# A change to a kernel

A Trainium2 kernel in Tile. Each change is traced through the code before it is run; then its result is given, and at the end why.

## The inputs

From the reference program:

~~~python
D_MODEL = 1024
BATCH = 1
SEQ = 512
DEPTH = 2
D_MIX = D_MODEL
D_POOL = D_MIX // 2
D_SGU = D_MIX // 2
POOL_WINDOWS = (2, 4, 8, 16)
N_POOL_GROUPS = len(POOL_WINDOWS)
POOL_GROUP_DIM = D_POOL // N_POOL_GROUPS
CHUNK = 128
SGU_HEADS = 4
SGU_HEAD_DIM = D_SGU // SGU_HEADS
D_IN = D_POOL + 2 * D_SGU
D_FF = 2816
CONV_WIDTH = 3
N_MOD = 6
DEEPNORM_ALPHA = (2.0 * DEPTH) ** 0.25
DEEPNORM_BETA = (8.0 * DEPTH) ** -0.25
LN_EPS = 1e-5
kernel_name = "hybrid_pool_sgu_convffn_deepnorm_adaln"
_first_inputs = setup_inputs
_narrow_inputs = setup_inputs
~~~

The reference program's inputs, by name, type and shape:

~~~text
x: float32 [1, 512, 1024]
c: float32 [1, 1024]
ada_w: float32 [2, 1024, 6144]
ada_b: float32 [2, 6144]
w_in: float32 [2, 1024, 1536]
pool_w: float32 [2, 4, 128, 128]
pool_scale: float32 [2, 512]
sgu_ln_g: float32 [2, 512]
sgu_ln_b: float32 [2, 512]
sgu_w: float32 [2, 4, 128, 128]
sgu_b: float32 [2, 4, 128]
w_out: float32 [2, 1024, 1024]
ln1_g: float32 [2, 1024]
ln1_b: float32 [2, 1024]
w_up: float32 [2, 1024, 5632]
conv_w: float32 [2, 3, 2816]
conv_b: float32 [2, 2816]
w_down: float32 [2, 2816, 1024]
ln2_g: float32 [2, 1024]
ln2_b: float32 [2, 1024]
~~~

## The kernel

This version passes the check below.

~~~python
from contextlib import ExitStack
import concourse.bass as bass
import concourse.tile as tile
from concourse import mybir
from concourse.masks import make_identity
from concourse._compat import with_exitstack
F32 = mybir.dt.float32
F32R = mybir.dt.float32r
AF = mybir.ActivationFunctionType
ALU = mybir.AluOpType
PSUM = bass.MemoryType.PSUM
P = 128
L = 2
D = 1024
S = 512
KD = D // P
NCH = S // P
DFF = 2816
NFF = DFF // P
HALF = 512
WINDOWS = (2, 4, 8, 16)
ALPHA = (2.0 * L) ** 0.25
EPS = 1e-5
FIRST = ((8, 0), (1,), (9, 2), (3,), (10,), (4,), (11,), (5,))
N_UNITS, N_RAW, N_ADA, N_SPLIT = 29, 4, 3, 6
AHEAD, N_IDLE = 2, (3, 16)
LENT = 12
MIX_FILL, OUT_FILL = (8, 4, 3, 1, 1, 1), (1, 2, 2, 1)
STAGES = ((0, 12), (12, 22))
C_ADAB, C_G1, C_B1, C_G2, C_B2 = 0, 48, 56, 64, 72
C_CW, C_CB, C_PS = 80, 80 + 3 * NFF, 80 + 4 * NFF
N_COLS = C_PS + 4
@with_exitstack
def trunk(ctx: ExitStack, tc: tile.TileContext, a: dict, out: bass.AP):
    nc = tc.nc
    V, G, A, T = nc.vector, nc.gpsimd, nc.scalar, nc.tensor
    const = ctx.enter_context(tc.tile_pool(name="const", bufs=1))
    units = ctx.enter_context(tc.tile_pool(name="units", bufs=N_UNITS))
    wraw = ctx.enter_context(tc.tile_pool(name="wraw", bufs=N_RAW))
    wsplit = ctx.enter_context(tc.tile_pool(name="wsplit", bufs=N_SPLIT))
    hpool = ctx.enter_context(tc.tile_pool(name="hpool", bufs=4))
    rows = ctx.enter_context(tc.tile_pool(name="rows", bufs=2))
    small = ctx.enter_context(tc.tile_pool(name="small", bufs=4))
    psum = ctx.enter_context(tc.tile_pool(name="psum", bufs=8, space=PSUM))
    ctx.enter_context(tc.manual_schedule())
    def unit(name, dt=F32):
        return units.tile([P, HALF], dt, tag="unit", name=name)
    def bank(name):
        return psum.tile([P, HALF], F32, tag="bank", name=name)
    def halves(hf):
        return slice(hf * HALF, (hf + 1) * HALF)
    def load(src, name, f=slice(0, 1024)):
        raw = wraw.tile([P, 1024], F32, tag="raw", name=f"raw_{name}")
        nc.sync.dma_start(raw[:, f], src[:, f])
        return raw
    araw = [const.tile([P, D], F32, name=f"ada{i}") for i in range(N_ADA)]
    xr = [const.tile([P, D], F32, name=f"xr{c}") for c in range(NCH)]
    lent = xr + [rows.tile([P, D], F32, tag="nrow", name=f"lent{i}") for i in range(2)]
    ada_free = araw + lent
    def among(t, ts):
        return any(t is x for x in ts)
    def load_ada(at, own=False):
        raw = next(t for t in ada_free if not own or among(t, araw))
        ada_free[:] = [t for t in ada_free if t is not raw]
        nc.sync.dma_start(raw, a["ada_w"][at])
        return raw
    class Parts:
        def renew(self, name):
            self.tiles = [hpool.tile([P, 4, S], F32R, tag="h", name=f"{name}{i}") for i in range(2)]
        def __getitem__(self, at):
            _, k, t = at
            if isinstance(k, slice):
                return self.tiles[k.start // 4][:, :, t]
            return self.tiles[k // 4][:, k % 4, t]
    hh, hl = Parts(), Parts()
    hh.renew("hh_0")
    hl.renew("hl_0")
    c_in = const.tile([P, KD], F32, name="c_in")
    nc.sync.dma_start(c_in, a["c"])
    cols = [const.tile([P, N_COLS], F32, name=f"cols{l}") for l in range(L)]
    rcnt = const.tile([P, 16], F32, name="rcnt")
    ident = const.tile([P, P], F32, name="ident")
    make_identity(nc, ident)
    c_th = const.tile([P, KD], F32, name="c_th")
    A.activation(c_th, c_in, AF.Tanh, scale=0.5)
    ident_r = const.tile([P, P], F32R, name="ident_r")
    V.tensor_copy(ident_r, ident)
    ones = const.tile([P, P], F32, name="ones")
    V.memset(ones, 1.0)
    V.scalar_tensor_tensor(c_th, c_th, 1.0, c_in, op0=ALU.add, op1=ALU.mult)
    c2 = const.tile([P, D], F32, name="c2")
    def spread(to, col, second=A.copy):
        for hf in range(2):
            ps = bank("spread")
            for j in range(4):
                k = 4 * hf + j
                T.transpose(ps[:, j * P : (j + 1) * P], col[:, k : k + 1].to_broadcast([P, P]), ident)
            (second if hf else A.copy)(to[:, halves(hf)], ps)
    idle = bank("idle")
    def idle_mms(n):
        for i in range(n):
            T.matmul(idle, ident_r, ident_r.unsqueeze(1).to_broadcast([P, 4, P]), start=True, stop=True)
    idle_mms(N_IDLE[0])
    spread(c2, c_th, V.tensor_copy)
    idle_mms(N_IDLE[1])
    neg_half = const.tile([P, 1], F32, name="neg_half")
    V.memset(neg_half, -0.5)
    sgc, sbc = [const.tile([P, L, 4], F32, name=n) for n in ("sgc", "sbc")]
    modc = [const.tile([P, 48], F32, name=f"modc{l}") for l in range(L)]
    order = []
    for l in range(L):
        w_in = (0, 1, 2, 3, 8, 9, 10, 11) if l else [i for f in FIRST for i in f]
        order += [("w_in", (l, i)) for i in (*w_in, *(i for i in range(4, 8) if i not in w_in))]
        order += [("w_out", (l, hf, i)) for hf in range(2) for i in range(4)]
        for j0, j1 in STAGES:
            order += [("w_up", (l, j, gv)) for j in range(j0, j1) for gv in range(2)]
            order += [("w_down", (l, hf, i)) for hf in range(2) for i in range(j0 // 2, j1 // 2)]
    raws, ready = [], []
    count = {"load": 0, "split": 0, "live": 0, "ahead": 0}
    def wload(n=1):
        for _ in range(n):
            i = count["load"]
            if i < len(order):
                name, at = order[i]
                raws.append(load(a[name][at], f"{name}{i}", slice(0, 1024) if i else halves(0)))
                count["load"] += 1
    def wsplit_next(in_units, defer):
        i = count["split"]
        if i == count["load"]:
            wload()
        raw = raws.pop(0)
        parts = []
        for hf in range(2):
            if in_units:
                src = raw[:, halves(hf)]
                hi, lo = unit(f"whi{i}_{hf}", F32R), unit(f"wlo{i}_{hf}", F32R)
                parts.append((hi, lo, 4 * hf))
            else:
                src = raw
                hi = wsplit.tile([P, 1024], F32R, tag="whi", name=f"whi{i}")
                lo = wsplit.tile([P, 1024], F32R, tag="wlo", name=f"wlo{i}")
                parts = [(hi, lo, 0), (hi, lo, 0)]
            def split(f, lo=lo, src=src, hi=hi):
                A.copy(hi[:, f], src[:, f])
                def lower():
                    V.tensor_tensor(lo[:, f], src[:, f], hi[:, f].bitcast(F32), op=ALU.subtract)
                if defer is None:
                    lower()
                else:
                    defer.append(lower)
            if i:
                split(slice(0, src.shape[-1]))
            else:
                split(halves(0))
                defer.append(lambda: split(halves(1)))
            if not in_units:
                break
        def at(k, n=1):
            hi, lo, k0 = parts[k // 4]
            w = slice((k - k0) * P, (k - k0 + n) * P)
            return hi[:, w], lo[:, w]
        count["split"] += 1
        count["live"] += not in_units
        ready.append((at, in_units))
    def refill(n=1, defer=None, in_units=False):
        for _ in range(n):
            if count["split"] < len(order) and (in_units or count["live"] < N_SPLIT):
                wsplit_next(in_units, defer)
                while count["load"] < min(len(order), count["split"] + count["ahead"]):
                    wload()
    def get():
        assert ready, count
        return ready.pop(0)
    def free(w):
        count["live"] -= not w[1]
    def mm3(ps, w, x, start, stop):
        T.matmul(ps, w[0], x[0], start=start, stop=False)
        T.matmul(ps, w[0], x[1], start=False, stop=False)
        T.matmul(ps, w[1], x[0], start=False, stop=stop)
    def mix_loads(l):
        tiles = [unit(f"{n}{l}") for n in ("poolw", "wst", "sb")]
        nc.sync.dma_start(tiles[0], a["pool_w"][l])
        nc.sync.dma_start(tiles[1], a["sgu_w"][l])
        nc.sync.dma_start(tiles[2], a["sgu_b"][l : l + 1, :].partition_broadcast(P))
        return tiles
    def first_mix_loads():
        tiles = mix_loads(0)
        with nc.allow_non_contiguous_dma(reason="columns of the gating norm"):
            for t, n in ((sgc, "sgu_ln_g"), (sbc, "sgu_ln_b")):
                for i in range(L):
                    nc.sync.dma_start(t[:, i, :], a[n][i].rearrange("(h d) -> d h", h=4))
        nc.sync.dma_start(cols[1], a["cols"][1])
        return tiles
    ada = [(0, v) for v in (2, 4, 3, 5)] + [(1, v) for v in (1, 0, 2, 4, 3, 5)]
    ada = [(l, v, n) for l, v in ada for n in range(KD)]
    ada_raw, ada_due, gates = [], [], {}
    ada_at = {"load": 0, "step": 0}
    def ada_sum(l, v, n, raw):
        o = 8 * v + n
        V.scalar_tensor_tensor(
            raw, raw, 0.5, c2, op0=ALU.mult, op1=ALU.mult, accum_out=modc[l][:, o : o + 1]
        )
        ada_free.append(raw)
    def ada_load(keep=0, most=9):
        for _ in range(most):
            i = ada_at["load"]
            own = i >= (24 if mixed else LENT)
            if i >= len(ada) or sum(1 for t in ada_free if not own or among(t, araw)) <= keep:
                return
            ada_raw.append(load_ada(ada[i], own))
            ada_at["load"] += 1
    mixed = []
    def hand_over():
        for c in range(NCH):
            nc.sync.dma_start(xr[c], a["x"][c * P : (c + 1) * P, :])
        mixed.append(True)
        ada_free[:] = [t for t in ada_free if among(t, araw)]
        for i in range(4):
            t = hpool.tile([P, 4, S], F32, tag="h", name=f"lent_h{i}").rearrange("p a b -> p (a b)")
            ada_free.extend([t[:, :D], t[:, D:]])
    def ada_flush(now=False):
        for due in ada_due:
            due[0] += 1
        while ada_due and (now or ada_due[0][0] >= 2):
            _, l, v = ada_due.pop(0)
            gates[l, v] = rows.tile([P, D], F32, tag="gate", name=f"gate{l}_{v}")
            spread(gates[l, v], modc[l][:, 8 * v : 8 * v + 8])
    def pump(n=1, upto=None):
        for _ in range(n):
            i = ada_at["step"]
            if i >= len(ada) or (upto is not None and ada[i][:2] not in upto):
                return
            ada_load(1)
            l, v, n_ = ada[i]
            ada_sum(l, v, n_, ada_raw.pop(0))
            if n_ == KD - 1:
                o = slice(8 * v, 8 * v + 8)
                V.tensor_tensor(modc[l][:, o], modc[l][:, o], cols[l][:, C_ADAB + 8 * v : C_ADAB + 8 * v + 8], op=ALU.add)
                if v in (2, 5):
                    ada_due.append([0, l, v])
            ada_at["step"] += 1
    def weave(gens, side=()):
        gens, side = list(gens), list(side)
        while gens or side:
            gens = [g for g in gens if next(g, 0) is None]
            if side:
                side.pop(0)()
    def affine_cols(l, sub, g, b):
        o = 24 * sub
        t_, s_ = modc[l][:, o : o + 8], modc[l][:, o + 8 : o + 16]
        ca = const.tile([P, KD], F32, name=f"A{l}_{sub}")
        cb = const.tile([P, KD], F32, name=f"B{l}_{sub}")
        V.tensor_scalar(ca, s_, 1.0, None, op0=ALU.add)
        V.tensor_tensor(cb, ca, b, op=ALU.mult)
        V.tensor_tensor(cb, cb, t_, op=ALU.add)
        V.tensor_tensor(ca, ca, g, op=ALU.mult)
        return ca, cb
    def rstd_of(st, name):
        mv = small.tile([P, 2], F32, tag="mv", name=f"mv_{name}")
        V.bn_aggr(mv, st)
        rs = small.tile([P, 1], F32, tag="rs", name=f"rs_{name}")
        V.tensor_scalar(rs, mv[:, 1:2], EPS, None, op0=ALU.add)
        G.tensor_tensor(rs, rs, neg_half, op=ALU.pow)
        return mv, rs
    def affine_norm(t, mv, rs, g, b, pieces=1, after=None):
        V.scalar_tensor_tensor(t, t, mv[:, 0:1], g, op0=ALU.subtract, op1=ALU.mult)
        n = t.shape[-1] // pieces
        for f in (slice(i * n, (i + 1) * n) for i in range(pieces)):
            V.scalar_tensor_tensor(t[:, f], t[:, f], rs, b[:, f], op0=ALU.mult, op1=ALU.add)
            if after:
                after(f)
    def residual(ps, c, hf, gate, f=slice(0, HALF), scale=None):
        t = unit(f"res{c}_{hf}")
        x = xr[c][:, halves(hf)][:, f]
        V.tensor_tensor(t[:, f], ps[:, f], gate[:, halves(hf)][:, f], op=ALU.mult)
        if scale is None:
            V.tensor_tensor(x, t[:, f], x, op=ALU.add)
        else:
            V.scalar_tensor_tensor(x, x, scale, t[:, f], op0=ALU.mult, op1=ALU.add)
    def turn(c, tag):
        ps = [bank(f"tr_{tag}{c}_{hf}") for hf in range(2)]
        for k in range(KD):
            T.transpose(ps[k // 4][:, (k % 4) * P : (k % 4 + 1) * P], xr[c][:, k * P : (k + 1) * P], ident)
        return ps
    def modulate(c, ps, tag, AB):
        ca, cb = AB
        cs = slice(c * P, (c + 1) * P)
        for hf in range(2):
            ks = slice(4 * hf, 4 * hf + 4)
            tmp = unit(f"ht_{tag}{c}_{hf}")
            for j in range(4):
                k, w = 4 * hf + j, slice(j * P, (j + 1) * P)
                A.activation(tmp[:, w], ps[hf][:, w], AF.Identity, bias=cb[:, k : k + 1], scale=ca[:, k : k + 1])
            t3 = tmp.rearrange("p (j t) -> p j t", j=4)
            A.copy(hh[:, ks, cs], t3)
            V.tensor_tensor(hl[:, ks, cs], t3, hh[:, ks, cs].bitcast(F32), op=ALU.subtract)
            yield
    later = []
    def next_residuals(grow, brow):
        for c in range(NCH):
            for row, op in ((grow, ALU.mult), (brow, ALU.add)):
                later.append(lambda c=c, row=row, op=op: V.tensor_tensor(xr[c], xr[c], row, op=op))
    def one_later():
        if later:
            later.pop(0)()
    def norm_rows(l, which):
        g = rows.tile([P, D], F32, tag="nrow", name=f"g{which}{l}")
        b = rows.tile([P, D], F32, tag="nrow", name=f"b{which}{l}")
        for t, n in ((g, "g"), (b, "b")):
            nc.sync.dma_start(t, a[f"ln{which}_{n}"][l : l + 1, :].partition_broadcast(P))
        return g, b
    def scaled(ts):
        for t in ts:
            A.activation(t, t, AF.Copy, scale=ALPHA)
        return ts
    def pair_mms(ps, c, w, act, i, n, f=slice(0, HALF)):
        cs = slice(c * P, (c + 1) * P)
        for j in range(2):
            ah, al = act[i + j]
            wh, wl = (t[:, f] for t in w[0](4 * j, 4))
            T.matmul(ps[:, f], ah[:, cs], wh, start=i + j == 0, stop=False)
            T.matmul(ps[:, f], ah[:, cs], wl, start=False, stop=False)
            T.matmul(ps[:, f], al[:, cs], wh, start=False, stop=i + j == n - 1)
    def project(act, hf, name, after):
        ps = [bank(f"{name}{hf}_{c}") for c in range(NCH)]
        n = len(act)
        for i in range(0, n, 2):
            w = get()
            for c in range(NCH):
                pair_mms(ps[c], c, w, act, i, n)
            free(w)
            ada_flush()
            after(i)
        return ps
    def project_and_norm(act, ps0, gate, tag, AB, scale=None):
        n = len(act)
        ws = [get() for _ in range(n // 2)]
        wload(count["split"] + 4 - count["load"])
        sts = [small.tile([P, 2, 6], F32, tag="st2", name=f"st{tag}{c}") for c in range(NCH)]
        lows = []
        def half(ps, c, hf):
            residual(ps, c, hf, gate, scale=scale)
            V.bn_stats(sts[c][:, hf, :], xr[c][:, halves(hf)])
        def split(n):
            refill(min(n, 4 - len(ready)), lows)
            while lows:
                lows.pop(0)()
        half(ps0[0], 0, 0)
        half(ps0[1], 1, 0)
        for c in range(NCH):
            ps = bank(f"{tag}pj1_{c}")
            for i in range(0, n, 2):
                pair_mms(ps, c, ws[i // 2], act, i, n)
                if c == NCH - 1:
                    free(ws[i // 2])
            if c == NCH - 1:
                split(2)
            before = modulate(c - 1, turn(c - 1, tag), tag, AB) if c else None
            half(ps, c, 1)
            mv, rs = rstd_of(sts[c], f"{tag}{c}")
            if c + 2 < NCH:
                half(ps0[c + 2], c + 2, 0)
            elif c == NCH - 1:
                split(1)
            V.tensor_scalar(xr[c], xr[c], mv[:, 0:1], rs, op0=ALU.subtract, op1=ALU.mult)
            if before:
                weave([before])
            if c == NCH - 1:
                split(4)
    def project_and_end(act, ps0, gate, grow, brow):
        n = len(act)
        ws = [get() for _ in range(n // 2)]
        sts = {}
        def stats(c, q):
            V.bn_stats(sts[c][:, q, :], xr[c][:, q * 256 : (q + 1) * 256])
        def first_half(c):
            sts[c] = small.tile([P, 4, 6], F32, tag="st4", name=f"end{c}")
            residual(ps0[c], c, 0, gate)
        def first_stats(c):
            stats(c, 0)
            stats(c, 1)
        for c in range(NCH):
            first_half(c)
        for c in range(NCH):
            first_stats(c)
        for c in range(NCH):
            parts = TOK if c == NCH - 1 else (slice(0, HALF),)
            for f in parts:
                ps = bank(f"end{c}_{f.start}")
                for i in range(0, n, 2):
                    pair_mms(ps, c, ws[i // 2], act, i, n, f)
                residual(ps, c, 1, gate, f=f)
                for q in range(f.start // 256, f.stop // 256):
                    stats(c, 2 + q)
            mv, rs = rstd_of(sts[c], f"end{c}")
            def store(f):
                nc.sync.dma_start(out[c * P : (c + 1) * P, f], xr[c][:, f])
            affine_norm(xr[c], mv, rs, grow, brow, 2, store)
    TOK = (slice(0, 256), slice(256, S))
    def feature_mms(ps, w, ts_=slice(0, S), ks=range(KD)):
        for k in ks:
            mm3(ps[:, ts_], w[0](k), (hh[:, k, ts_], hl[:, k, ts_]), k == 0, k == KD - 1)
    def after_norm(name, tag, AB):
        tiles = []
        for i in range(4):
            if i == 2:
                last = turn(NCH - 1, tag)
            tiles.append((bank(f"{name}{i}"), get()))
            feature_mms(*tiles[i], TOK[0])
        weave([modulate(NCH - 1, last, tag, AB)])
        refill(2)
        for ps, w in tiles:
            feature_mms(ps, w, TOK[1])
            free(w)
        return [ps for ps, w in tiles]
    A0 = const.tile([P, KD], F32, name="A0_0")
    B0 = const.tile([P, KD], F32, name="B0_0")
    scale_b = const.tile([P, KD], F32, name="scale_b")
    def first_load(k):
        if k >= KD:
            ada_load(1, 4)
            return
        raw = [load_ada((0, 1, k))]
        if k == 0:
            nc.sync.dma_start(cols[0], a["cols"][0])
        raw.append(load_ada((0, 0, k)))
        x = unit(f"xT{k}")
        nc.sync.dma_start(x, a["xT"][k])
        wload(len(FIRST[k]))
        if k == 0:
            nc.sync.dma_start(raws[0][:, halves(1)], a["w_in"][0, FIRST[0][0]][:, halves(1)])
        firsts.append((x, raw))
        if k == 1:
            nc.sync.dma_start(rcnt, a["rcnt"])
    def first_h(k, x, raw):
        o = slice(k, k + 1)
        for v in range(2):
            ada_sum(0, 1 - v, k, raw[v])
            if k > 1 and v == 0:
                first_lo(k - 1)
        if k:
            for to, v, b in ((A0, 8, scale_b), (B0, 0, cols[0][:, C_ADAB : C_ADAB + 8])):
                A.activation(to[:, o], modc[0][:, v + k : v + k + 1], AF.Identity, bias=b[:, o])
        else:
            V.tensor_tensor(A0[:, o], modc[0][:, 8:9], scale_b[:, o], op=ALU.add)
            V.tensor_tensor(B0[:, o], modc[0][:, o], cols[0][:, C_ADAB : C_ADAB + 1], op=ALU.add)
        A.activation(hh[:, k, :], x, AF.Identity, bias=B0[:, o], scale=A0[:, o])
        A.activation(x, x, AF.Identity, bias=B0[:, o], scale=A0[:, o])
    def first_lo(k):
        V.tensor_tensor(hl[:, k, :], firsts[k][0], hh[:, k, :].bitcast(F32), op=ALU.subtract)
    def first_w(k, defer=None):
        for i in FIRST[k]:
            refill(1, defer, in_units=3 < i < 8)
    v_ps = [bank(f"v0_{c}") for c in range(NCH)]
    a_ps, a_w, v_w, u_w, firsts, late = [], [], [], [], [], []
    for k in range(2):
        first_load(k)
    V.tensor_scalar(scale_b, cols[0][:, C_ADAB + 8 : C_ADAB + 16], 1.0, None, op0=ALU.add)
    refill(1, late)
    first_h(0, *firsts[0])
    late.pop(0)()
    second = late.pop(0)
    refill(1, late)
    first_lo(0)
    late.pop(0)()
    second()
    for k in range(KD):
        first_load(k + 2)
        old = len(a_ps)
        for i in FIRST[k]:
            if i >= 8:
                v_w.append(get())
            elif i < 4:
                a_ps.append(bank(f"a0_{i}"))
                a_w.append(get())
            else:
                u_w.append(get())
        if k + 1 < KD:
            first_w(k + 1, late)
            first_h(k + 1, *firsts[k + 1])
            for f in late:
                f()
            late.clear()
        else:
            first_lo(k)
        for ps, w in zip(a_ps[old:], a_w[old:]):
            for i in range(k):
                mm3(ps, w[0](i), (hh[:, i, :], hl[:, i, :]), i == 0, False)
        products = []
        for ps, w in zip(a_ps, a_w):
            wh, wl = w[0](k)
            products.append((ps, wh, wl, hh[:, k, :], hl[:, k, :], False))
        wh, wl = v_w[-1][0](4 * (k % 2), 4)
        for c in range(NCH):
            cs = slice(c * P, (c + 1) * P)
            products.append((v_ps[c], wh, wl, hh[:, k, cs], hl[:, k, cs], True))
        if k == 0:
            products = products[1:] + products[:1]
        for ps, wh, wl, h, _, turned in products:
            for i, w in enumerate((wh, wl)):
                x, y = (h, w) if turned else (w, h)
                T.matmul(ps, x, y, start=k == 0 and i == 0, stop=False)
        for ps, wh, wl, _, h, turned in products:
            x, y = (h, wh) if turned else (wh, h)
            T.matmul(ps, x, y, start=False, stop=k == KD - 1)
        if k % 2:
            free(v_w[-1])
    for w in a_w:
        free(w)
    ready[:0] = u_w
    done = a_ps
    def v_mms(ps, w, k):
        wh, wl = w[0](4 * (k % 2), 4)
        for c in range(NCH):
            cs = slice(c * P, (c + 1) * P)
            T.matmul(ps[c], hh[:, k, cs], wh, start=k == 0, stop=False)
            T.matmul(ps[c], hh[:, k, cs], wl, start=False, stop=False)
            T.matmul(ps[c], hl[:, k, cs], wh, start=False, stop=k == KD - 1)
    count["ahead"] = AHEAD
    wload(2)
    for l in range(L):
        col = cols[l]
        fill = () if l else ((0, 2), (0, 4), (0, 3))
        if l:
            done = after_norm(f"in{l}_", f"n2_{l - 1}_", AB1)
            refill(3)
            poolw, wst, sb = mix_loads(l)
            next_residuals(grow2, brow2)
        at, lows = [], []
        for g in range(4):
            at.append(unit(f"at{g}"))
            A.copy(at[g], done[g])
            if l == 0 and g % 2:
                count["ahead"] = 0
                refill(1, lows)
                count["ahead"] = AHEAD
        mix, pooled = [None] * 8, []
        def pool_group(g):
            w, s = WINDOWS[g], at[g]
            if w == 2:
                n = unit(f"ws{g}")
                V.tensor_tensor(n[:, 1:], s[:, : S - 1], s[:, 1:], op=ALU.subtract)
                V.memset(n[:, :1], 0.0)
                pooled.append(n)
                return
            for i in range(g + 1):
                d = 1 << i
                n = unit(f"ws{g}_{i}")
                V.tensor_tensor(n[:, d:], s[:, d:], s[:, : S - d], op=ALU.add)
                V.tensor_copy(n[:, :d], s[:, :d])
                s = n
            V.scalar_tensor_tensor(s[:, : w - 1], s[:, : w - 1], float(w), rcnt[:, : w - 1], op0=ALU.mult, op1=ALU.mult)
            V.scalar_tensor_tensor(s, at[g], -float(w), s, op0=ALU.mult, op1=ALU.add)
            pooled.append(s)
        psc = small.tile([P, 4], F32, tag="psc", name=f"psc{l}")
        for g in range(4):
            V.tensor_scalar(psc[:, g : g + 1], col[:, C_PS + g : C_PS + g + 1], 1.0 / WINDOWS[g], None, op0=ALU.mult)
        def pool_mix(g):
            ps = bank(f"pm{g}")
            T.matmul(ps, poolw[:, g * P : (g + 1) * P], pooled[g], start=True, stop=True)
            sc = psc[:, g : g + 1]
            mix[g] = unit(f"mh{g}", F32R), unit(f"ml{g}", F32R)
            A.activation(mix[g][0], ps, AF.Copy, scale=sc)
            yield
            V.scalar_tensor_tensor(
                mix[g][1], ps, sc, mix[g][0].bitcast(F32), op0=ALU.mult, op1=ALU.subtract
            )
        vn = []
        def v_norm(c, ps):
            t = unit(f"v{c}")
            vn.append(t)
            nm, ss = [small.tile([P, 1], F32, tag=n, name=f"{n}{l}_{c}") for n in ("vnm", "vss")]
            A.activation(t, ps, AF.Gelu_apprx_tanh, accum_out=nm)
            A.activation(nm, nm, AF.Copy, scale=-1.0 / HALF)
            A.activation(ps, t, AF.Square, bias=nm, accum_out=ss)
            yield
            G.tensor_scalar(ss, ss, 1.0 / HALF, EPS, op0=ALU.mult, op1=ALU.add)
            G.tensor_tensor(ss, ss, neg_half, op=ALU.pow)
            G.tensor_tensor(nm, nm, ss, op=ALU.mult)
            yield
            A.activation(t, t, AF.Identity, bias=nm, scale=ss)
        zb = unit(f"zb{l}")
        def z_bias():
            ps = bank(f"rw{l}")
            T.matmul(ps, ones, wst, start=True, stop=True)
            yield
            for h in range(4):
                o = slice(h * P, (h + 1) * P)
                V.scalar_tensor_tensor(zb[:, o], ps[:, o], sbc[:, l, h : h + 1], sb[:, o], op0=ALU.mult, op1=ALU.add)
        z_ps = []
        def z_mix(h):
            z = unit(f"z{h}")
            V.scalar_tensor_tensor(
                z.rearrange("p (c t) -> p c t", c=NCH),
                z_ps[h].rearrange("p (c t) -> p c t", c=NCH),
                sgc[:, l, h : h + 1],
                zb[:, h * P : (h + 1) * P].unsqueeze(1).to_broadcast([P, NCH, P]),
                op0=ALU.mult,
                op1=ALU.add,
            )
            V.tensor_tensor(z, z, u[h], op=ALU.mult)
            mix[4 + h] = unit(f"mh{4 + h}", F32R), unit(f"ml{4 + h}", F32R)
            A.copy(mix[4 + h][0], z)
            yield
            V.tensor_tensor(mix[4 + h][1], z, mix[4 + h][0].bitcast(F32), op=ALU.subtract)
        def z_mms():
            for h in range(4):
                z_ps.append(bank(f"z{h}"))
                for c in range(NCH):
                    T.matmul(
                        z_ps[h][:, c * P : (c + 1) * P],
                        vn[c][:, h * P : (h + 1) * P],
                        wst[:, h * P : (h + 1) * P],
                        start=True,
                        stop=True,
                    )
        u = []
        def u_tile(i):
            w, ps = get(), bank(f"u{i}")
            feature_mms(ps, w)
            free(w)
            ada_flush()
            u.append(unit(f"u{i}"))
            return ps
        def u_gelu(i, ps):
            A.activation(u[i], ps, AF.Gelu_apprx_tanh)
        def step(gens):
            return [g for g in gens if next(g, 0) is None]
        def lower_triangles():
            w3 = wst.rearrange("p (h t) -> p h t", h=4)
            G.affine_select(
                out=w3, in_=w3, pattern=[[0, 4], [1, P]], compare_op=ALU.is_ge, fill=0.0, base=0, channel_multiplier=-1
            )
        if l:
            lower_triangles()
            v_ps = [bank(f"v{l}_{c}") for c in range(NCH)]
            for k in range(KD):
                if k % 2 == 0:
                    w = get()
                v_mms(v_ps, w, k)
                if k % 2:
                    free(w)
                    pool_group(k // 2)
                    one_later()
                    refill(1)
            weave([v_norm(c, v_ps[c]) for c in range(NCH)])
            for i in range(4):
                ps = u_tile(i)
                refill(1)
                u_gelu(i, ps)
                work = []
                if i == 0:
                    work = [z_bias()]
                if i == 2:
                    z_mms()
                    work = [z_mix(0), z_mix(1), pool_mix(0), pool_mix(1)]
                if i == 3:
                    work = [pool_mix(2), pool_mix(3), z_mix(2), z_mix(3)]
                weave(work)
                one_later()
        else:
            pump(MIX_FILL[0] - 1, fill)
            poolw, wst, sb = first_mix_loads()
            lower_triangles()
            pump(1, fill)
            pool_group(0)
            norms = step([v_norm(c, v_ps[c]) for c in range(NCH)])
            ps = u_tile(0)
            pool_group(1)
            lows.pop(0)()
            pump(MIX_FILL[1], fill)
            norms = step(norms)
            u_gelu(0, ps)
            wload()
            ps = u_tile(1)
            step(norms)
            u_gelu(1, ps)
            pool_group(2)
            lows.pop(0)()
            wload()
            ps = u_tile(2)
            zbias = z_bias()
            next(zbias)
            pms = step([pool_mix(0), pool_mix(1)])
            u_gelu(2, ps)
            pool_group(3)
            next(zbias, 0)
            refill(1)
            ps = u_tile(3)
            hand_over()
            step(pms)
            pump(MIX_FILL[2], fill)
            pms = step([pool_mix(2), pool_mix(3)])
            u_gelu(3, ps)
            refill(1, late)
            z_mms()
            pump(MIX_FILL[3], fill)
            late.pop()()
            step(pms)
            refill(1, late)
            zs = step([z_mix(0), z_mix(1)])
            late.pop()()
            pump(MIX_FILL[4], fill)
            step(zs)
            refill(1, late)
            zs = step([z_mix(2), z_mix(3)])
            late.pop()()
            pump(MIX_FILL[5], fill)
            step(zs)
        def after_out(i):
            refill(1)
            pump(OUT_FILL[i // 2] if l == 0 else 1, fill)
        ps0 = project(mix, 0, f"out{l}_", after_out)
        pump(len(ada), fill)
        ada_flush(True)
        if l == 0:
            hh.renew("hh")
            hl.renew("hl")
        AB = affine_cols(l, 1, col[:, C_G1 : C_G1 + 8], col[:, C_B1 : C_B1 + 8])
        project_and_norm(mix, ps0, gates[l, 2], f"n1_{l}_", AB, None if l else ALPHA)
        grow, brow = norm_rows(l, 1)
        more = l + 1 < L
        for s, (j0, j1) in enumerate(STAGES):
            act = []
            def pair(j, pg, pv):
                y = unit(f"y{j}")
                cw = C_CW + 3 * j
                A.activation(
                    y, pg, AF.Identity, bias=col[:, C_CB + j : C_CB + j + 1], scale=col[:, cw + 2 : cw + 3]
                )
                yield
                V.scalar_tensor_tensor(
                    y[:, 1:], pg[:, : S - 1], col[:, cw + 1 : cw + 2], y[:, 1:], op0=ALU.mult, op1=ALU.add
                )
                V.scalar_tensor_tensor(
                    y[:, 2:], pg[:, : S - 2], col[:, cw : cw + 1], y[:, 2:], op0=ALU.mult, op1=ALU.add
                )
                A.activation(y, y, AF.Gelu_apprx_tanh)
                yield
                V.tensor_tensor(y, y, pv, op=ALU.mult)
                gh, gl = unit(f"gh{j}", F32R), unit(f"gl{j}", F32R)
                A.copy(gh, y)
                yield
                V.tensor_tensor(gl, y, gh.bitcast(F32), op=ALU.subtract)
                act.append((gh, gl))
            fill = ((l, 5), (l + 1, 1), (l + 1, 0)) if s == 0 else ((l + 1, 2), (l + 1, 4), (l + 1, 3))
            side = [refill, lambda: pump(1, fill)]
            j = j0
            if s == 0:
                up = after_norm(f"up{l}_", f"n1_{l}_", AB)
                next_residuals(grow, brow)
                weave([pair(0, *up[:2]), pair(1, *up[2:])], side * 4)
                scaled((grow, brow))
                j = 2
            while j < j1:
                up = []
                for gv in range(2):
                    w = get()
                    up.append(bank(f"up{gv}"))
                    feature_mms(up[gv], w)
                    free(w)
                ada_flush()
                weave([pair(j, *up)], side * 2)
                j += 1
                one_later()
            if s == 1:
                grow2, brow2 = norm_rows(l, 2)
                if more:
                    later.append(lambda: scaled((grow2, brow2)))
            def after_down(i):
                one_later()
                refill(1)
                pump(1, fill)
            ps0 = project(act, 0, f"down{l}_{s}_", after_down)
            pump(len(ada), fill)
            ada_flush(True)
            if s == 0:
                for c in range(NCH):
                    residual(ps0[c], c, 0, gates[l, 5])
                ps1 = project(act, 1, f"down{l}_{s}_", after_down)
                for c in range(NCH):
                    residual(ps1[c], c, 1, gates[l, 5])
        AB1 = affine_cols(l + 1, 0, col[:, C_G2 : C_G2 + 8], col[:, C_B2 : C_B2 + 8]) if more else None
        if more:
            project_and_norm(act, ps0, gates[l, 5], f"n2_{l}_", AB1)
        else:
            project_and_end(act, ps0, gates[l, 5], grow2, brow2)
def _layout(i):
    import numpy as np
    f = {k: np.asarray(v) for k, v in i.items()}
    def col(v):
        return v.reshape(L, -1, P).transpose(0, 2, 1)
    cw = f["conv_w"].reshape(L, 3, NFF, P).transpose(0, 3, 2, 1).reshape(L, P, 3 * NFF)
    cols = [col(f[n]) for n in ("ada_b", "ln1_g", "ln1_b", "ln2_g", "ln2_b")]
    cols += [cw, col(f["conv_b"]), col(f["pool_scale"])]
    w_in = f["w_in"]
    w_au = w_in[:, :, :1024].reshape(L, KD, P, 8, P).transpose(0, 3, 2, 1, 4).reshape(L, 8, P, 1024)
    w_v = w_in[:, :, 1024:].reshape(L, 4, 2, P, HALF).transpose(0, 1, 3, 2, 4).reshape(L, 4, P, 1024)
    def by_half(w):
        n = w.shape[1] // (2 * P)
        return w.reshape(L, n, 2, P, 2, HALF).transpose(0, 4, 1, 3, 2, 5).reshape(L, 2, n, P, 1024)
    t = {
        "x": f["x"][0],
        "xT": f["x"][0].T.reshape(KD, P, S),
        "c": f["c"].reshape(KD, P).T,
        "cols": np.concatenate(cols, axis=2),
        "ada_w": f["ada_w"].reshape(L, D, 6, KD, P).transpose(0, 2, 3, 4, 1),
        "w_in": np.concatenate([w_au, w_v], axis=1),
        "pool_w": f["pool_w"].transpose(0, 2, 1, 3).reshape(L, P, 512),
        "sgu_w": f["sgu_w"].transpose(0, 3, 1, 2).reshape(L, P, 512),
        "sgu_b": f["sgu_b"].reshape(L, 512),
        "sgu_ln_g": f["sgu_ln_g"],
        "sgu_ln_b": f["sgu_ln_b"],
        "w_out": by_half(f["w_out"]),
        "w_up": f["w_up"].reshape(L, KD, P, 2, NFF, P).transpose(0, 4, 3, 2, 1, 5).reshape(L, NFF, 2, P, 1024),
        "w_down": by_half(f["w_down"]),
        "rcnt": np.broadcast_to(1.0 / np.arange(1, 17, dtype=np.float32), (P, 16)),
    }
    for n in ("ln1_g", "ln1_b", "ln2_g", "ln2_b"):
        t[n] = f[n]
    return {k: np.ascontiguousarray(v) for k, v in t.items()}
def kernel(**inputs):
    import concourse.bacc as _bacc
    from concourse.bass_utils import run_bass_kernel_spmd as _run
    nc = _bacc.Bacc("TRN2", target_bir_lowering=False, num_devices=1)
    arrays, args = {}, {}
    for name, v in _layout(inputs).items():
        arrays[f"in_{name}_dram"] = v
        args[name] = nc.dram_tensor(f"in_{name}_dram", v.shape, mybir.dt.from_np(v.dtype), kind="ExternalInput").ap()
    out = nc.dram_tensor("out_dram", (S, D), F32, kind="ExternalOutput").ap()
    with tile.TileContext(nc) as tc:
        trunk(tc, args, out)
    r = _run(nc, [arrays], core_ids=[0])
    return r.results[0]["out_dram"].reshape(1, S, D)
~~~

## The check

Each version is built for the chip and then run in the instruction-level simulator with its race detector on. The run must end, and the outputs must be finite and agree with the reference within bounds. A version can fail by a data race, a semaphore race, a deadlock, NaN or inf, wrong values, a read of memory that it has not written, or a refusal by the build. The simulator fills memory that was never written with NaN and refuses most reads of bytes that still belong to an earlier tile. Tile gives a tile its slot at its first write; tiles of one tag take their slots in the order in which the code first writes them, while other ready work may be reordered; a deadlock over slots is found when the kernel is built.

## Change 1, to the kernel above

~~~diff
--- before.py
+++ after.py
@@ -21,7 +21,12 @@
 WINDOWS = (2, 4, 8, 16)
 ALPHA = (2.0 * L) ** 0.25
 EPS = 1e-5
-FIRST = ((8, 0), (1,), (9, 2), (3,), (10,), (4,), (11,), (5,))
+FIRST_LOADS = ("k", 8, "k", 0, "k", 1, 2, 3, 9, "k", 10, "k", "k", "k", "k", 4, 5, 11)
+FIRST = tuple(i for i in FIRST_LOADS if i != "k")
+FIRST_STEPS = (
+    "s0 t0 c0 h0 d0 e0 s1 x0 f0 l0 t1 c1 d1 h1 s2 x1 l1 t2 c2 d2 c3 h2 d3 c4 x2 d4 c5 l2 s3 t3 c6 d5 d6 h3 s4 "
+    "x3 l3 t4 s5 h4 t5 x4 l4 s6 h5 x5 t6 l5 s7 h6 x6 t7 l6 c7 h7 d7 c8 x7 d8 c9 l7 d9"
+)
 N_UNITS, N_RAW, N_ADA, N_SPLIT = 29, 4, 3, 6
 AHEAD, N_IDLE = 2, (3, 16)
 LENT = 12
@@ -109,7 +114,7 @@
     modc = [const.tile([P, 48], F32, name=f"modc{l}") for l in range(L)]
     order = []
     for l in range(L):
-        w_in = (0, 1, 2, 3, 8, 9, 10, 11) if l else [i for f in FIRST for i in f]
+        w_in = (0, 1, 2, 3, 8, 9, 10, 11) if l else list(FIRST)
         order += [("w_in", (l, i)) for i in (*w_in, *(i for i in range(4, 8) if i not in w_in))]
         order += [("w_out", (l, hf, i)) for hf in range(2) for i in range(4)]
         for j0, j1 in STAGES:
@@ -416,99 +421,102 @@
     A0 = const.tile([P, KD], F32, name="A0_0")
     B0 = const.tile([P, KD], F32, name="B0_0")
     scale_b = const.tile([P, KD], F32, name="scale_b")
-    def first_load(k):
-        if k >= KD:
-            ada_load(1, 4)
-            return
-        raw = [load_ada((0, 1, k))]
-        if k == 0:
-            nc.sync.dma_start(cols[0], a["cols"][0])
-        raw.append(load_ada((0, 0, k)))
-        x = unit(f"xT{k}")
-        nc.sync.dma_start(x, a["xT"][k])
-        wload(len(FIRST[k]))
-        if k == 0:
-            nc.sync.dma_start(raws[0][:, halves(1)], a["w_in"][0, FIRST[0][0]][:, halves(1)])
-        firsts.append((x, raw))
-        if k == 1:
-            nc.sync.dma_start(rcnt, a["rcnt"])
-    def first_h(k, x, raw):
-        o = slice(k, k + 1)
-        for v in range(2):
-            ada_sum(0, 1 - v, k, raw[v])
-            if k > 1 and v == 0:
-                first_lo(k - 1)
-        if k:
-            for to, v, b in ((A0, 8, scale_b), (B0, 0, cols[0][:, C_ADAB : C_ADAB + 8])):
-                A.activation(to[:, o], modc[0][:, v + k : v + k + 1], AF.Identity, bias=b[:, o])
+    v_ps = [bank(f"v0_{c}") for c in range(NCH)]
+    a_ps, firsts, lows, late = [], [], [], []
+    weights, had, used, there = [], {}, {}, []
+    def first_loads():
+        while had["load"] < len(FIRST_LOADS):
+            if FIRST_LOADS[had["load"]] == "k":
+                k = len(firsts)
+                if len(ada_free) < 2:
+                    return
+                raw = [load_ada((0, 1, k))]
+                if k == 0:
+                    nc.sync.dma_start(cols[0], a["cols"][0])
+                raw.append(load_ada((0, 0, k)))
+                x = unit(f"xT{k}")
+                nc.sync.dma_start(x, a["xT"][k])
+                firsts.append((x, raw))
+            else:
+                if count["load"] == N_RAW + had["low"]:
+                    return
+                wload()
+                if count["load"] == 1:
+                    nc.sync.dma_start(raws[0][:, halves(1)], a["w_in"][0, FIRST[0]][:, halves(1)])
+                if count["load"] == 2:
+                    nc.sync.dma_start(rcnt, a["rcnt"])
+            had["load"] += 1
+            if had["load"] == len(FIRST_LOADS):
+                ada_load(1, 4)
+    def first_mms():
+        for k in range(KD):
+            for i, (w, which) in enumerate(weights):
+                if which == "u" or (which == "v" and k // 2 != FIRST[i] - 8):
+                    continue
+                ps = v_ps if which == "v" else [a_ps[FIRST[i]]]
+                for hp, wp in (("h", "c"), ("h", "d"), ("l", "c")):
+                    wn = wp + str(i) if i or not k else {"c": "e0", "d": "f0"}[wp]
+                    if (k, i, hp, wp) in used or hp + str(k) not in there or wn not in there:
+                        continue
+                    used[k, i, hp, wp] = True
+                    ht = hh if hp == "h" else hl
+                    for c, bank_ in enumerate(ps):
+                        n = had.setdefault((which, c if which == "v" else i), 0)
+                        first, last = n == 0, n == 3 * KD - 1
+                        had[which, c if which == "v" else i] += 1
+                        if which == "v":
+                            T.matmul(
+                                bank_, ht[:, k, c * P : (c + 1) * P], w[0](4 * (k % 2), 4)[wp == "d"], start=first, stop=last
+                            )
+                        else:
+                            T.matmul(bank_, w[0](k)[wp == "d"], ht[:, k, :], start=first, stop=last)
+                if which == "v" and sum(1 for u_ in used if u_[1] == i) == 6 and k % 2:
+                    if ("free", i) not in had:
+                        had["free", i] = True
+                        free(w)
+    def first_step(step):
+        kind, n = step[0], int(step[1:])
+        o = slice(n, n + 1)
+        if kind in "st":
+            ada_sum(0, "ts".index(kind), n, firsts[n][1]["st".index(kind)])
+        elif kind == "h":
+            if n:
+                for to, v, b in ((A0, 8, scale_b), (B0, 0, cols[0][:, C_ADAB : C_ADAB + 8])):
+                    A.activation(to[:, o], modc[0][:, v + n : v + n + 1], AF.Identity, bias=b[:, o])
+            else:
+                V.tensor_tensor(A0[:, o], modc[0][:, 8:9], scale_b[:, o], op=ALU.add)
+                V.tensor_tensor(B0[:, o], modc[0][:, o], cols[0][:, C_ADAB : C_ADAB + 1], op=ALU.add)
+            A.activation(hh[:, n, :], firsts[n][0], AF.Identity, bias=B0[:, o], scale=A0[:, o])
+        elif kind == "x":
+            A.activation(firsts[n][0], firsts[n][0], AF.Identity, bias=B0[:, o], scale=A0[:, o])
+        elif kind == "l":
+            V.tensor_tensor(hl[:, n, :], firsts[n][0], hh[:, n, :].bitcast(F32), op=ALU.subtract)
+        elif kind == "c":
+            i = FIRST[n]
+            refill(1, lows, in_units=3 < i < 8)
+            if i < 4:
+                a_ps.append(bank(f"a0_{i}"))
+            weights.append((ready.pop(), "a" if i < 4 else "u" if i < 8 else "v"))
         else:
-            V.tensor_tensor(A0[:, o], modc[0][:, 8:9], scale_b[:, o], op=ALU.add)
-            V.tensor_tensor(B0[:, o], modc[0][:, o], cols[0][:, C_ADAB : C_ADAB + 1], op=ALU.add)
-        A.activation(hh[:, k, :], x, AF.Identity, bias=B0[:, o], scale=A0[:, o])
-        A.activation(x, x, AF.Identity, bias=B0[:, o], scale=A0[:, o])
-    def first_lo(k):
-        V.tensor_tensor(hl[:, k, :], firsts[k][0], hh[:, k, :].bitcast(F32), op=ALU.subtract)
-    def first_w(k, defer=None):
-        for i in FIRST[k]:
-            refill(1, defer, in_units=3 < i < 8)
-    v_ps = [bank(f"v0_{c}") for c in range(NCH)]
-    a_ps, a_w, v_w, u_w, firsts, late = [], [], [], [], [], []
-    for k in range(2):
-        first_load(k)
+            for _ in range(2 if 3 < FIRST[n] < 8 else 1):
+                lows.pop(0)()
+            had["low"] += kind == "f" or (kind == "d" and n > 0)
+        if kind not in "stx":
+            there.append(step)
+            first_mms()
+        first_loads()
+    had.update(load=0, low=0)
+    count["ahead"] = -len(order)
     V.tensor_scalar(scale_b, cols[0][:, C_ADAB + 8 : C_ADAB + 16], 1.0, None, op0=ALU.add)
-    refill(1, late)
-    first_h(0, *firsts[0])
-    late.pop(0)()
-    second = late.pop(0)
-    refill(1, late)
-    first_lo(0)
-    late.pop(0)()
-    second()
-    for k in range(KD):
-        first_load(k + 2)
-        old = len(a_ps)
-        for i in FIRST[k]:
-            if i >= 8:
-                v_w.append(get())
-            elif i < 4:
-                a_ps.append(bank(f"a0_{i}"))
-                a_w.append(get())
-            else:
-                u_w.append(get())
-        if k + 1 < KD:
-            first_w(k + 1, late)
-            first_h(k + 1, *firsts[k + 1])
-            for f in late:
-                f()
-            late.clear()
-        else:
-            first_lo(k)
-        for ps, w in zip(a_ps[old:], a_w[old:]):
-            for i in range(k):
-                mm3(ps, w[0](i), (hh[:, i, :], hl[:, i, :]), i == 0, False)
-        products = []
-        for ps, w in zip(a_ps, a_w):
-            wh, wl = w[0](k)
-            products.append((ps, wh, wl, hh[:, k, :], hl[:, k, :], False))
-        wh, wl = v_w[-1][0](4 * (k % 2), 4)
-        for c in range(NCH):
-            cs = slice(c * P, (c + 1) * P)
-            products.append((v_ps[c], wh, wl, hh[:, k, cs], hl[:, k, cs], True))
-        if k == 0:
-            products = products[1:] + products[:1]
-        for ps, wh, wl, h, _, turned in products:
-            for i, w in enumerate((wh, wl)):
-                x, y = (h, w) if turned else (w, h)
-                T.matmul(ps, x, y, start=k == 0 and i == 0, stop=False)
-        for ps, wh, wl, _, h, turned in products:
-            x, y = (h, wh) if turned else (wh, h)
-            T.matmul(ps, x, y, start=False, stop=k == KD - 1)
-        if k % 2:
-            free(v_w[-1])
-    for w in a_w:
-        free(w)
-    ready[:0] = u_w
+    first_loads()
+    for step in FIRST_STEPS.split():
+        first_step(step)
+    for w, which in weights:
+        if which == "a":
+            free(w)
+    ready[:0] = [w for w, which in weights if which == "u"]
     done = a_ps
+    ada_load(1, 4)
     def v_mms(ps, w, k):
         wh, wl = w[0](4 * (k % 2), 4)
         for c in range(NCH):
~~~

### Trace

1. Hunks in the diff's order.
- Constants: `FIRST` becomes a flat tuple taken from `FIRST_LOADS`; `FIRST_STEPS` is a string of steps.
- Order: `w_in` for layer 0 becomes `list(FIRST)`, which selects DRAM blocks of `w_in`.
- Removed: `first_load`, `first_h`, `first_lo`, `first_w`, the two early calls `for k in range(2): first_load(k)`, and the `for k in range(KD)` loop.
- Added `first_loads`: DMAs into ada tiles, `cols[0]`, `xT` units, tag "raw" (4 slots), `rcnt`.
- Added `first_mms`: matmuls into `v_ps` (4 banks) and `a_ps` (4 banks).
- Added `first_step`: splits on tags "whi"/"wlo" (6 slots), plus `A0`, `B0`, `hh`, `hl`.
- Driver: `had.update`, `count["ahead"] = -len(order)`, the kept `V.tensor_scalar(scale_b, ...)`, then `first_loads()`, the step loop, frees and an extra `ada_load(1, 4)`.

2. The order list. `FIRST` = (8, 0, 1, 2, 3, 9, 10, 4, 5, 11), ten entries, and 6 and 7 follow from `range(4, 8)`. That gives 12 `w_in` blocks, each once. `ready[:0]` later receives the entries tagged "u" (4, 5), and 6, 7 follow them from later refills, so `u_tile` takes 4, 5, 6, 7. The line `ready[:0] = [w for w, which in weights if which == "u"]` closes this.

3. Deferred lowers. Does each d step pop the right closure? At `c0`, split 0 puts [lower of half 0, split of half 1] on `lows`. `d0` pops the first, `e0` runs the half-1 copy and appends its lower, and `f0` pops that. `c5`, `c6`, `d5`, `d6` are first in, first out. Indices 7 and 8 are blocks 4 and 5, held in units with two lowers each, and `range(2 if 3 < FIRST[n] < 8 else 1)` pops two. The queue is empty after `d9`. Closed.

4. Raw slots. The guard is `count["load"] == N_RAW + had["low"]`. The initial call takes k0, block 8, k1, block 0, k2, blocks 1 and 2, and stops at block 3 with count 4 and low 0. Load 4 is issued after `f0`, the last reader of raw 0. `d1` allows load 5 and `d2` allows load 6. At `c4` count is at least 7, so `if i == count["load"]` is not taken. Every reuse follows the old tile's last reader in the code. Closed.

5. Ada tiles. `ada_free` starts with 3 + 4 + 2 = 9. Three k loads leave 3. k3 takes two after `d1`. After `s2`, `t2` and `d2` there are 3 + 6 - 2 = 7, which serves k4, k5, k6 and leaves 1; k7 waits for `s3`. All come before `s4` to `s7` read them. `"ts".index("s")` is 1 and `"st".index("s")` is 0, so `s` sums the v=1 block loaded first. Closed.

6. Split slots. Live reaches 5 after `c4`. Weight 0 has its six products once `l1` is in `there`, so `free` runs before `c5`. By hand: `c0` to `c2` give 3, with one freed at `l1`, so the figure just before `c2` is 1. Correction to the count of 5: live is 4 after `c4`, 5 after `c5`, 6 after `c6`. Block 9 is freed at `l3` and block 10 at `l5`, so `c9` raises 4 to 5, below `N_SPLIT`. Tile takes slots from a free pool, so `c9` need not displace block 0. Closed.

7. Accumulation. For k=1 and weight 0, `wn` is "e0" or "f0", matching the half-1 split. Each a bank gets 8 × 3 = 24 products, and each v bank gets 8 × 3 = 24 over its four weights. `first` is n == 0 and `last` is n == 23, so one opening and one closing matmul per bank. The eight products that wait on earlier k or later weights are caught up on the next `first_mms` call, and `d9` finishes k=6, 7 of block 11. The Trainium skill's PSUM page says a group's first matmul clears the bank's bits and the rest add; each group here has its own bank. Closed.

8. `cols[0]` and `scale_b`. Who writes `cols[0]` before its first read? The tile is made by `cols = [const.tile([P, N_COLS], F32, name=f"cols{l}") for l in range(L)]`, with no data. The driver now reads, in this order:
`had.update(load=0, low=0)`
`count["ahead"] = -len(order)`
`V.tensor_scalar(scale_b, cols[0][:, C_ADAB + 8 : C_ADAB + 16], 1.0, None, op0=ALU.add)`
`first_loads()`
The only DMA into `cols[0]` is `nc.sync.dma_start(cols[0], a["cols"][0])` under `if k == 0` inside `first_loads`.

9. Could an earlier call reach that DMA? `first_loads` is called inside `first_step` and after the `tensor_scalar`. `had` is `{}` until `had.update`, so an earlier call would fail on `had["load"]`. `first_mix_loads` loads `cols[1]` only, and much later. The two removed `first_load(k)` calls stood before the `tensor_scalar` and carried this DMA; their replacement stands after it.

10. Does Tile repair it? Dependencies follow the code's order of accesses. The VectorE read comes first and has no producer; the DMA, a later write, can only be ordered behind the read as write after read. So columns 8 to 15 of `cols[0]` are read with no write behind them, and the tile, given its slot at its first write, has none at this read. If the read were let through, the bytes would be the NaN fill, and `A0` would carry it through `scale_b[:, o]` at `h0`.

11. Remaining places. `rcnt` is loaded in the initial call, before `pool_group`. `B0` reads `cols[0]` at `h0`, after the DMA. `late` stays defined and empty for the mix phase, and `lows` is rebound in the layer loop. The second `ada_load(1, 4)` is bounded by its limit of 4 loads. Nothing else fails.

12. Weighing. The read of `cols[0]` ahead of its only DMA is certain on every schedule, and it precedes the whole step loop. It should be met first as a read of memory never written, whether at build or in the simulator; NaN in `scale_b` would be a consequence. The forecast is a failure by an unwritten read.

Verdict before the run: it reads memory that it has not written, or goes out of bounds (chance of passing: 3 in 100).

### Result

The version read memory that it had not written, or went out of bounds.

~~~text
RuntimeError: Attempt to read data for sbuf tensor cols0_96 (id: 20) accessed memory that's uninitialized
~~~

## Trying a fix

Step 8 found this fault: `cols0_96` is `cols[0]`, and its uninitialized access fits the read of columns 8 to 15 by `V.tensor_scalar(scale_b, ...)`. A repair must put that read behind the DMA in `first_loads()`; exchanging the two calls keeps the new schedule intact.

~~~diff
--- before.py
+++ after.py
@@ -508,6 +508,6 @@
     had.update(load=0, low=0)
     count["ahead"] = -len(order)
+    first_loads()
     V.tensor_scalar(scale_b, cols[0][:, C_ADAB + 8 : C_ADAB + 16], 1.0, None, op0=ALU.add)
-    first_loads()
     for step in FIRST_STEPS.split():
         first_step(step)
~~~

The initial `first_loads()` always handles `k == 0`, so the DMA into `cols[0]` precedes the read and Tile makes VectorE wait for it. `scale_b` is still written before `h0`. No tile or slot is added. The remaining risk is a hidden fault in the new steps; recounted, `c6` finds five live splits and `c9` four, below `N_SPLIT`, and 12 `ada` blocks are summed before `hand_over`. A pass is likely. Chance of passing: 88 in 100.

The patched version passed the check.

The run confirms that the exchange ends the refused read and that no second fault shows; the patched version was not run on a chip. The patch cures the fault: the DMA now produces what `scale_b` reads. It gives up no part of the change, and the wait it adds on that DMA is one the data needs. The printed code shows no other read of `cols[0]` ahead of its DMA.

## Why change 1 failed

Tile takes dependencies from the order in which the code accesses a tile, so outside dynamic loops and the bodies of `tile_critical` sections a DMA issued after a read can never feed it. The check refuses most reads of memory that was never written, this one included. Before the change, `for k in range(2): first_load(k)` stood ahead of the `V.tensor_scalar` line and carried the DMA at k = 0.

A chip would be harmed (not run): by the code, `scale_b` would be built from whatever SBUF held and would enter `A0` in all eight columns, scaling all eight blocks of the first `hh` and `hl`, from which layer 0 takes its `w_in` products; the `hh` and `hl` renewed later in layer 0 use `AB` instead.

The trace in hindsight. The forecast was right. Steps 8 and 9 decided it, by finding the sole DMA and showing that no earlier call could reach it.

The message reports a read that reached memory of `cols0_96` and was refused because that memory was uninitialized, so in the run the tile had an address. For step 12's "at build or in the simulator" this points to the simulator.

Step 7 is false in "The eight products": catch-up is larger. `c2` alone finds h0, l0, h1 and l1 (4), `d2` adds 2, `c3` adds 4, already 10. The conclusion on groups is unaffected.

The patched version passed, which supports the closings on raw slots, ada tiles and split slots in the simulator.

To carry over. When a change moves a load or another write, find for each read of that tile the write that fills the bytes it reads, and check that this write still comes ahead of the read in the order in which the code issues them.
